# A change to a kernel

A Trainium2 kernel in Tile. Each change is traced through the code before it is run; then its result is given, and at the end why.

## The inputs

From the reference program:

~~~python
D_MODEL = 2048
BATCH = 1
SEQ = 512
DEPTH = 2
SB_HEADS = 8
SB_HEAD_DIM = 128
SB_WIDTH = SB_HEADS * SB_HEAD_DIM
POOL_WINDOWS = (2, 4, 8, 16)
POOL_GROUPS = len(POOL_WINDOWS)
POOL_WIDTH = D_MODEL - SB_WIDTH
POOL_GROUP_DIM = POOL_WIDTH // POOL_GROUPS
MIX_WIDTH = SB_WIDTH + POOL_WIDTH
EVEN_IN = 4 * SB_WIDTH + 2 * POOL_WIDTH
BLOCK_Q = 128
RWKV_HEAD_DIM = 64
RWKV_HEADS = D_MODEL // RWKV_HEAD_DIM
DECAY_LORA = 96
ICLR_LORA = 96
GN_EPS = 64e-5
L2_EPS = 1e-12
LN_EPS = 1e-5
DEEPNORM_ALPHA = (2 * DEPTH) ** 0.25
DEEPNORM_BETA = (8 * DEPTH) ** -0.25
N_EVEN = (DEPTH + 1) // 2
N_ODD = DEPTH // 2
kernel_name = "hybrid_stickbreak_pool_rwkv7"
_drawn_inputs = setup_inputs
def setup_inputs(seed: int = 0) -> dict:
    key = jax.random.key(seed)
    ks = list(jax.random.split(key, 32))
    f32 = jnp.float32
    def nrm(i, shape, scale):
        return scale * jax.random.normal(ks[i], shape, f32)
    def unif(i, shape, lo, hi):
        return jax.random.uniform(ks[i], shape, f32, lo, hi)
    D = D_MODEL
    H, N = RWKV_HEADS, RWKV_HEAD_DIM
    return {
        'x': nrm(0, (BATCH, SEQ, D), 1.0),
        'ev_w_in': nrm(1, (N_EVEN, D, EVEN_IN), D ** -0.5),
        'ev_w_pool': nrm(2, (N_EVEN, POOL_GROUPS, POOL_GROUP_DIM, POOL_GROUP_DIM), POOL_GROUP_DIM ** -0.5),
        'ev_pool_scale': 1.0 + nrm(3, (N_EVEN, POOL_WIDTH), 0.1),
        'ev_w_out': nrm(4, (N_EVEN, MIX_WIDTH, D), DEEPNORM_BETA * MIX_WIDTH ** -0.5),
        'od_mu': unif(5, (N_ODD, 6, D), 0.0, 1.0),
        'od_w_r': nrm(6, (N_ODD, D, D), D ** -0.5),
        'od_w_k': nrm(7, (N_ODD, D, D), D ** -0.5),
        'od_w_v': nrm(8, (N_ODD, D, D), D ** -0.5),
        'od_w_g': nrm(9, (N_ODD, D, D), D ** -0.5),
        'od_w0': unif(10, (N_ODD, D), -6.0, 1.0),
        'od_w1': nrm(11, (N_ODD, D, DECAY_LORA), D ** -0.5),
        'od_w2': nrm(12, (N_ODD, DECAY_LORA, D), 0.5 * DECAY_LORA ** -0.5),
        'od_a0': nrm(13, (N_ODD, D), 0.1),
        'od_a1': nrm(14, (N_ODD, D, ICLR_LORA), D ** -0.5),
        'od_a2': nrm(15, (N_ODD, ICLR_LORA, D), 0.5 * ICLR_LORA ** -0.5),
        'od_k_k': 0.85 + nrm(16, (N_ODD, D), 0.05),
        'od_k_a': 1.0 + nrm(17, (N_ODD, D), 0.05),
        'od_r_k': nrm(18, (N_ODD, H, N), 0.1),
        'od_gn_w': 1.0 + nrm(19, (N_ODD, D), 0.05),
        'od_gn_b': nrm(20, (N_ODD, D), 0.02),
        'od_w_o': nrm(21, (N_ODD, D, D), DEEPNORM_BETA * D ** -0.5),
        'ln_g': 1.0 + nrm(22, (DEPTH, D), 0.02),
        'ln_b': nrm(23, (DEPTH, D), 0.02),
    }
def setup_inputs(seed=0):
    import zlib
    import numpy as np
    out = dict(_drawn_inputs(seed))
    spreads = {}
    factors = {'ev_pool_scale': 4.506,
     'od_w1': 8.0,
     'od_w2': 8.0,
     'od_a0': 8.0,
     'od_k_k': 38.881,
     'od_k_a': 6.398,
     'od_gn_w': 7.106,
     'od_gn_b': 26.939}
    for name, (base, spread) in spreads.items():
        noise = np.random.default_rng([zlib.crc32(name.encode()), seed]).standard_normal(out[name].shape)
        drawn = base * np.exp(spread * noise) if base else spread * noise
        out[name] = __import__('jax').numpy.asarray(drawn.astype(out[name].dtype))
    for name, factor in factors.items():
        out[name] = (out[name] * factor).astype(out[name].dtype)
    return out
~~~

## The kernel

This version passes the check below. Parts that the changes do not touch are left out, as marked.

~~~python
import math
from contextlib import ExitStack
import concourse.bass as bass
import concourse.tile as tile
from concourse import mybir
from concourse.masks import make_identity
F32 = mybir.dt.float32
F32R = mybir.dt.float32r
I32 = mybir.dt.int32
AF = mybir.ActivationFunctionType
ALU = mybir.AluOpType
AX = mybir.AxisListType
PSUM = bass.MemoryType.PSUM
DRAM = bass.MemoryType.DRAM
P = 128
S = 512
D = 2048
NK = D // P
NT = S // P
ALPHA = 4.0 ** 0.25
LN_EPS = 1e-5
GN_EPS = 64e-5
L2_EPS = 1e-12
BIG = 1.0e30
PO, LA, VP, LV, GP, VJ = (13.5, 20), (8, 15), (21.5, 25), (16, 24.5), (0.5, 9), (5.5, 17)
Q14, A13, B13, A14, B14, A15, B15, Q15 = (0, 3), (0.5, 5.5), (6, 12), (0, 10), (3, 12), (0, 9), (0.5, 11.5), (0, 11.5)
class Kernel:
    def __init__(self, ctx, tc, ins, out):
        self.ctx, self.tc, self.nc = ctx, tc, tc.nc
        self.i = ins
        self.side = []
        self.out = out
    def pump(self):
        if self.side:
            self.side.pop(0)()
    def flush(self):
        while self.side:
            self.pump()
    def setup(self):
        nc, tc, ctx = self.nc, self.tc, self.ctx
        self.cst = ctx.enter_context(tc.tile_pool(name="cst", bufs=1))
        self.dram = ctx.enter_context(tc.tile_pool(name="dram", bufs=1, space=DRAM))
# ... lines 43 to 45 left out
        c.tile([P, 40], F32, name="pad0")
        ident = self.ident = c.tile([P, P], F32, name="ident")
        make_identity(nc, ident)
        self.eps = {}
        for e in (LN_EPS, GN_EPS):
            t = self.eps[e] = c.tile([P, 1], F32, name=f"eps{len(self.eps)}")
            nc.gpsimd.memset(t, e)
    def open_pools(self):
        tc = self.tc
        self.ps_ctx = self.ctx.enter_context(ExitStack())
        self.psg = self.ps_ctx.enter_context(tc.tile_pool(name="psg", bufs=4, space=PSUM))
        self.psa = self.ps_ctx.enter_context(tc.tile_pool(name="psa", bufs=4, space=PSUM))
        self.wctx = self.ctx.enter_context(ExitStack())
        self.wp = self.wctx.enter_context(tc.tile_pool(name="wp", bufs=3))
        self.ww = 1024
    def run(self):
        nc, tc = self.nc, self.tc
        self.setup()
        cp = self.lctx.enter_context(tc.tile_pool(name="cst1", bufs=1, side="right"))
        mixed, mix_ctx = self.layer0(cp)
        xhat_d = self.dram.tile([S, D], F32, name="xhat_d")
        x1_ctx = self.ctx.enter_context(ExitStack())
        xp = x1_ctx.enter_context(tc.tile_pool(name="x1", bufs=1))
        x1 = [xp.tile([P, S + 1], F32, name=f"x1_{k}") for k in range(NK)]
        for k in range(NK):
            nc.gpsimd.memset(x1[k][:, 0:1], 0.0)
        self.layer0_out(mixed, xhat_d, x1)
        mix_ctx.close()
        x1_d = self.dram.tile([S, D], F32, name="x1_d")
        mixed, y_d = self.layer1(x1, x1_ctx, xhat_d, x1_d)
        self.psg = self.ctx.enter_context(tc.tile_pool(name="psg1", bufs=4, space=PSUM))
        self.layer1_out(x1_d, mixed, y_d)
    def vectors(self):
# ... lines 79 to 103 left out
        with self.tc.tile_pool(name="vecs", bufs=len(groups)) as vp:
            for gi, (g, used) in enumerate(groups):
                t = vp.tile([P, P], F32, tag="vrow", name=f"vrow{gi}")
                for n, f, at, r in g:
                    nc.sync.dma_start(t[at:at + r, :], f)
                pt = self.psa.tile([P, 512], F32, tag="a", name=f"vps{gi}")
                nc.tensor.transpose(pt[:, :used], t[:used, :], self.ident[:used, :used])
                v = self.cst.tile([P, used], F32, name=f"vec{gi}")
# ... lines 112 to 114 left out
    def split(self, hi, lo, src, eng=None, parts=1):
        self.nc.scalar.copy(hi, src)
        n = src.shape[1] // parts
        for q in range(parts):
            sl = slice(q * n, q * n + n)
            (eng or self.nc.vector).tensor_sub(lo[:, sl], src[:, sl], hi[:, sl].bitcast(F32))
    def mm3(self, ps, ah, al, bh, bl, start, stop):
        mm = self.nc.tensor.matmul
        mm(ps, ah, bh, start=start, stop=False)
        mm(ps, ah, bl, start=False, stop=False)
        mm(ps, al, bh, start=False, stop=stop)
    def wunit(self, ap, a, b, pool=None, bufs=None, eng=None):
        pool = pool or self.wp
        ww = self.ww
        raw = self.wp.tile([P, ww], F32, tag="wraw", name="wraw", bufs=3)[:, :a * b].rearrange("p (a b) -> p a b", a=a)
        self.nc.sync.dma_start(raw, ap)
        kw = {"bufs": bufs} if bufs else {}
        hi = pool.tile([P, ww], F32R, tag="whi", name="whi", **kw)[:, :a * b].rearrange("p (a b) -> p a b", a=a)
        lo = pool.tile([P, ww], F32R, tag="wlo", name="wlo", **kw)[:, :a * b].rearrange("p (a b) -> p a b", a=a)
        self.split(hi, lo, raw, eng, a if eng else 1)
        return hi, lo
    def gemm_a(self, W, c0, xs, evac, kblocks=NK, feed=None):
        ps = [self.psg.tile([P, S], F32, tag="g", name=f"ga{n}") for n in range(2)]
# ... lines 138 to 155 left out
    def rsqrt(self, pool, v, eps, n, name, rows=P):
        nc = self.nc
        T = lambda tag, dt=F32: pool.tile([rows, n], dt, tag=tag, name=tag + name)
# ... lines 159 to 173 left out
    def rsqrt_eps(self, pool, v, eps, n, name, scale=1.0):
        nc = self.nc
        T = lambda tag: pool.tile([P, n], F32, tag=tag, name=tag + name, bufs=2)
# ... lines 177 to 190 left out
    def layer0(self, cp):
        nc, tc, i = self.nc, self.tc, self.i
        x = i["x"][0]
        W = i["ev_w_in"][0]
        xs_ctx = ExitStack()
        xp = xs_ctx.enter_context(tc.tile_pool(name="x0", bufs=1))
        xs = [xp.tile([P, 2, S], F32R, name=f"x0_{k}") for k in range(NK)]
        with tc.tile_pool(name="xload", bufs=2) as lp:
            for c in range(4):
                xc = lp.tile([P, NT, 512], F32, tag="xc", name="xc")
                nc.sync.dma_start(xc, x[:, c * 512:(c + 1) * 512].rearrange("(t p) d -> p t d", p=P))
                for kk in range(4):
                    pt = self.psa.tile([P, S], F32, tag="a", name="xT")
# ... lines 204 to 208 left out
        with tc.tile_pool(name="c1tmp", bufs=1) as tp:
            self.consts1(cp, tp)
        mixp_ctx = ExitStack()
        op = xs_ctx.enter_context(tc.tile_pool(name="o0", bufs=1))
        oh = [op.tile([P, S], F32, name=f"oh{h}") for h in range(8)]
        pl = xs_ctx.enter_context(tc.tile_pool(name="pl", bufs=1))
# ... lines 215 to 219 left out
        mp = mixp_ctx.enter_context(tc.tile_pool(name="mix0", bufs=1, side="right"))
        mixed = [mp.tile([P, 2, S], F32R, name=f"mixed{k}") for k in range(NK)]
# ... lines 222 to 232 left out
    def attention(self, ctx, W, xs, oh):
        nc, tc = self.nc, self.tc
        cp = ctx.enter_context(tc.tile_pool(name="attc", bufs=1))
        ap = ctx.enter_context(tc.tile_pool(name="att", bufs=1))
        nc.scalar.preload_act_table_set("natural_log_exp_and_others")
        msk = cp.tile([P, P], F32, name="msk")
        nc.gpsimd.memset(msk, 1.0)
        nc.gpsimd.affine_select(msk, msk, [[1, P]], ALU.is_gt, 0.0, base=0, channel_multiplier=-1)
        tmp = cp.tile([P, P], F32, name="atmp")
        tri = cp.tile([P, P], F32R, name="tri")
        ones = cp.tile([P, P], F32R, name="ones")
        mbig = cp.tile([P, P], F32R, name="mbig")
        idr = cp.tile([P, P], F32R, name="idr")
        tmp2 = cp.tile([P, P], F32, name="atmp2")
# ... lines 247 to 258 left out
        TOT = 1280
        qscale = float(128 ** -0.5)
        for hp in range(4):
            q, k, vT = {}, {}, {}
            def ev_q(n, ps):
                t = q[n] = ap.tile([P, 2, S], F32R, tag="q", name="q", bufs=2)
                nc.scalar.activation(t[:, 0, :], ps, AF.Copy, scale=qscale)
                nc.vector.scalar_tensor_tensor(t[:, 1, :], ps, qscale, t[:, 0, :].bitcast(F32), ALU.mult, ALU.subtract)
            def ev_k(n, ps):
                t = k[n] = ap.tile([P, 2, S], F32R, tag="k", name="k", bufs=2)
                self.split(t[:, 0, :], t[:, 1, :], ps)
            def ev_v(n, ps):
                t = vT[n] = ap.tile([P, S], F32, tag="vT", name="vT", bufs=2)
                nc.scalar.copy(t, ps)
# ... lines 273 to 281 left out
    def head(self, ap, q, k, vT, o, msk, tri, ones, mbig, idr, off, width, bank, bcol, boff, bw, TOT):
        nc = self.nc
        mm = nc.tensor.matmul
        vt = self.psa.tile([P, S], F32, tag="a", name="vt")
        for s in range(4):
            nc.tensor.transpose(vt[:, s * P:(s + 1) * P], vT[:, s * P:(s + 1) * P], self.ident)
        v = ap.tile([P, 2, S], F32R, tag="v", name="v", bufs=2)
        self.split(v[:, 0, :], v[:, 1, :], vt)
        z = [self.psa.tile([P, S], F32, tag="a", name=f"z{b}") for b in range(3)]
        e = ap.tile([P, TOT], F32, tag="e", name="e")
        sp = ap.tile([P, TOT], F32, tag="sp", name="sp")
# ... lines 293 to 296 left out
        zc = ap.tile([P, TOT], F32, tag="zc", name="zc")
# ... lines 298 to 306 left out
        sh = ap.tile([P, 2, TOT], F32R, tag="sh", name="sh")
        self.split(sh[:, 0, :], sh[:, 1, :], sp)
        yield
        inc = [self.psa.tile([P, S], F32, tag="a", name=f"inc{b}") for b in range(3)]
# ... lines 311 to 321 left out
        w = ap.tile([P, TOT], F32, tag="e", name="w")
        nc.scalar.activation(w, zc, AF.Exp)
        wh = ap.tile([P, 2, TOT], F32R, tag="sh", name="wh")
        self.split(wh[:, 0, :], wh[:, 1, :], w)
        yield
        po = self.psa.tile([P, S], F32, tag="a", name="po")
# ... lines 328 to 333 left out
    def gate(self, ap, ps, val, mixed):
        nc = self.nc
        th = ap.tile([P, S], F32, tag="th", name="th", bufs=2)
        nc.scalar.activation(th, ps, AF.Tanh, scale=0.5)
        nc.vector.scalar_tensor_tensor(th, th, 1.0, ps, ALU.add, ALU.mult)
        nc.vector.tensor_mul(th, th, val)
        self.split(mixed[:, 0, :], mixed[:, 1, :], th)
    def pooling(self, ap, W, xs):
        nc, tc = self.nc, self.tc
        rc = ap.tile([P, 16], F32, name="rc")
        for t in range(16):
            nc.gpsimd.memset(rc[:, t:t + 1], 1.0 / (t + 1))
        hs = ap.tile([P, 8], F32, name="hs")
        nc.vector.tensor_scalar(hs, self.vec["psc"], 0.5, None, ALU.mult)
        PAD = 16
        for g in range(4):
            win = 2 << g
            pd = {}
            def ev_u(n, ps):
                a = ap.tile([P, PAD + S], F32, tag="pa", name="pa")
                b = ap.tile([P, PAD + S], F32, tag="pb", name="pb")
                cc = ap.tile([P, PAD + S], F32, tag="pc", name="pc")
# ... lines 356 to 366 left out
                t = pd[n] = ap.tile([P, 2, S], F32R, tag="pd", name="pd", bufs=2)
# ... lines 368 to 371 left out
            for n in range(2):
                pm = self.psa.tile([P, S], F32, tag="a", name="pm")
# ... lines 374 to 376 left out
                t = ap.tile([P, S], F32, tag="ob", name="ob", bufs=2)
                nc.scalar.activation(t, pm, AF.Copy, scale=hs[:, 2 * g + n:2 * g + n + 1])
                yield t
    def proj_ln(self, ctx, W, mixed, residual, after, first=None, start=None):
        nc, tc = self.nc, self.tc
        rp = ctx.enter_context(tc.tile_pool(name="wres", bufs=1))
        sp = ctx.enter_context(tc.tile_pool(name="lns", bufs=1))
        st = [sp.tile([P, D], F32, name=f"s{t}") for t in range(NT)]
        stats = [sp.tile([P, 8, 6], F32, name=f"st{t}") for t in range(NT)]
        def unit(c0, k0, nk, w, pool=None, bufs=None):
            return self.wunit(W[k0 * P:(k0 + nk) * P, c0:c0 + w].rearrange("(k p) n -> p k n", p=P),
                              nk, w, pool, bufs)
        def evac(t, c0, w, ps):
            sl = st[t][:, c0:c0 + w]
            nc.vector.scalar_tensor_tensor(sl, residual(t, c0, w), ALPHA, ps, ALU.mult, ALU.add)
            for j in range(c0, c0 + w, 256):
                nc.vector.bn_stats(stats[t][:, j // 256, :], st[t][:, j:j + 256])
        def mms(ps, t, k, w, kk):
            tk = slice(t * P, (t + 1) * P)
            self.mm3b(ps, mixed[k][:, 0, tk], mixed[k][:, 1, tk], w[0][:, kk, :], w[1][:, kk, :], k == 0, k == NK - 1)
        for c0, wd in ((0, 512), (512, 512), (1024, 512), (1536, 256)):
# ... lines 398 to 402 left out
            ps = [self.psg.tile([P, 512], F32, tag="g", name=f"gb{t}")[:, :wd] for t in range(NT)]
# ... lines 404 to 420 left out
        for t in range(NT):
            ps = self.psg.tile([P, 512], F32, tag="g", name="gb")[:, :256]
# ... lines 423 to 425 left out
            mv = sp.tile([P, 2], F32, tag="mv", name="mv", bufs=2)
# ... lines 427 to 434 left out
    def mm3b(self, ps, ah, al, bh, bl, start, stop):
        mm = self.nc.tensor.matmul
        mm(ps, ah, bh, start=start, stop=False)
        mm(ps, al, bh, start=False, stop=False)
        mm(ps, ah, bl, start=False, stop=stop)
    def layer0_out(self, mixed, xhat_d, x1):
        nc, tc = self.nc, self.tc
        x = self.i["x"][0]
        with ExitStack() as ctx:
            xr = ctx.enter_context(tc.tile_pool(name="xres", bufs=2))
            def residual(t, c0, w):
                r = xr.tile([P, 512], F32, tag="xr", name="xr")[:, :w]
                nc.sync.dma_start(r, x[t * P:(t + 1) * P, c0:c0 + w])
                return r
            def after(t, sf, mean, rstd):
# ... lines 450 to 452 left out
                for c in range(4):
                    pt = self.psa.tile([P, 512], F32, tag="a", name="x1ps")
# ... lines 455 to 466 left out
    def consts1(self, cp, tp):
        nc = self.nc
        f = lambda n, w=P: tp.tile([P, w], F32, name="c1" + n)
        mk = self.mk = cp.tile([P, 192], F32, name="mk")
# ... lines 471 to 481 left out
        self.md = cp.tile([P, 64], F32, name="md")
        nc.vector.tensor_copy(self.md, t16)
        nc.vector.tensor_sub(t32, t32, t16)
        self.om = cp.tile([P, 2], F32, name="om")
        nc.vector.tensor_copy(self.om, t32[:, ::32])
        self.hm = cp.tile([P, 2], F32, name="hm")
# ... lines 488 to 493 left out
        self.qm = cp.tile([P, 2], F32, name="qm")
# ... lines 495 to 497 left out
        self.omu = cp.tile([P, 96], F32, name="omu")
        nc.vector.tensor_scalar(self.omu, self.vec["mu"], -1.0, 1.0, ALU.mult, ALU.add)
        self.pcs = cp.tile([P, 16, 8], F32, name="pcs")
        self.hv = {}
        for n in ("w0", "a0", "kk", "ka"):
            t = self.hv[n] = cp.tile([P, 16], F32, name="h" + n)
            nc.vector.tensor_scalar(t, self.vec[n], 0.5, None, ALU.mult)
        t = self.hv["oka"] = cp.tile([P, 16], F32, name="oka")
        nc.vector.tensor_scalar(t, self.vec["ka"], -0.5, 1.0, ALU.mult, ALU.add)
    def consts2(self, xp, kp):
        nc = self.nc
        f = lambda n, w=P: kp.tile([P, w], F32, tag="lng" if n == "bo" else "lnb", name="c2" + n)
# ... lines 510 to 513 left out
        self.bo = xp.tile([P, P], F32R, name="bor")
# ... lines 515 to 520 left out
        self.sel = kp.tile([P, 16, 32], F32R, name="selr")
        nc.vector.tensor_copy(self.sel.rearrange("p a b -> p (a b)"), sel)
        self.rst = xp.tile([P, 8, 64], F32, name="rst")
        nc.gpsimd.memset(self.rst, 1.0)
        nc.gpsimd.memset(self.rst[:, :, 0:1], 0.0)
    def mixes(self, mp, tp, x1, j, ks=range(NK), tag="mx", bufs=None):
        nc = self.nc
        for k in ks:
            m = mp.tile([P, 2, S], F32R, tag=tag, name=tag, **({"bufs": bufs} if bufs else {}))
            t = tp.tile([P, S], F32, tag="mxf", name="mxf", bufs=3)
            c = slice(j * 16 + k, j * 16 + k + 1)
            nc.scalar.activation(t, x1[k][:, 1:], AF.Copy, scale=self.omu[:, c])
            nc.vector.scalar_tensor_tensor(t, x1[k][:, :S], self.vec["mu"][:, c], t, ALU.mult, ALU.add)
            self.split(m[:, 0, :], m[:, 1, :], t)
            yield m
    def layer1(self, x1, x1_ctx, xhat_d, x1_d):
        nc, tc, i = self.nc, self.tc, self.i
        dr = self.dram
        k_d = dr.tile([16, P, S], F32, name="k_d")
        g_d = dr.tile([16, P, S], F32, name="g_d")
        rn_d = dr.tile([32, S], F32, name="rn_d")
        ar_d = dr.tile([16, P, 1024], F32, name="ar_d")
        bk_d = dr.tile([16, P, 1024], F32, name="bk_d")
        bc_d = dr.tile([16, P, S], F32, name="bc_d")
        m_d = self.m_d = dr.tile([16, P, S], F32, name="m_d")
        mp = self.lctx.enter_context(tc.tile_pool(name="mx", bufs=16, side="right"))
        hp = x1_ctx.enter_context(tc.tile_pool(name="lora", bufs=1))
        xp = x1_ctx.enter_context(tc.tile_pool(name="xx", bufs=1))
        tp = x1_ctx.enter_context(tc.tile_pool(name="l1t", bufs=1))
        def spill(dst, n, c, ps):
            t = tp.tile([P, S], F32, tag="sp", name="spill", bufs=2)
            nc.scalar.copy(t, ps)
            nc.sync.dma_start(dst[c], t)
            return t
        m, feed = [], self.mixes(mp, tp, x1, 2)
        hid, lps = {}, {}
        with tc.tile_pool(name="kph", bufs=1) as kp:
            self.consts2(xp, kp)
            ss = self.psa.tile([P, S], F32, tag="a", name="ssq")
            for nm in "wa":
                lps[nm] = self.psa.tile([P, S], F32, tag="a", name="lo" + nm)[:96, :]
            def ev_k(c, n, ps):
                p = 2 * c + n
                t = tp.tile([P, S], F32, tag="sp", name="spill", bufs=2)
# ... lines 565 to 567 left out
                sq = tp.tile([P, S], F32, tag="sp", name="sq", bufs=2)
                nc.scalar.activation(sq, ps, AF.Square, scale=self.vec["kk"][:, p:p + 1])
                sr = kp.tile([P, 2, S], F32R, tag="sqr", name="sqr", bufs=2)
                self.split(sr[:, 0, :], sr[:, 1, :], sq)
                def add():
                    for j in range(2):
                        nc.tensor.matmul(ss[:32, :], self.sel[:, p, :], sr[:, j, :],
                                         start=p == 0 and j == 0, stop=p == 15 and j == 1)
                self.side.append(add)
            ln = {}
            gate = [None, kp.tile([P, 1], F32, name="gate")]
            def token_layout(t, c):
                sl = slice(c * 512, c * 512 + 512)
                if t == 0:
                    for n, ap in (("g", i["ln_g"]), ("b", i["ln_b"])):
                        ln[n] = kp.tile([P, 512], F32, tag="ln" + n, name="ln" + n)
                        nc.sync.dma_start(ln[n], ap[0:1, sl].to_broadcast([P, 512]))
                r = kp.tile([P, 512], F32, tag="xr", name="xr", bufs=2)
                nc.sync.dma_start(r, xhat_d[t * P:(t + 1) * P, sl])
                nc.gpsimd.tensor_mul(r, r, ln["g"])
                nc.gpsimd.tensor_add(r, r, ln["b"])
                nc.sync.dma_start(x1_d[t * P:(t + 1) * P, sl], r)
            for c in range(8):
# ... lines 591 to 596 left out
                for nm, j, w in (("w", 1, i["od_w1"][0]), ("a", 4, i["od_a1"][0])):
# ... lines 598 to 600 left out
                    wr = kp.tile([P, 3, 96], F32, tag="l1r", name="l1r")[:, :nk]
                    nc.sync.dma_start(wr, w[ks[0] * P:(ks[-1] + 1) * P, :].rearrange("(k p) n -> p k n", p=P))
                    wh = kp.tile([P, 2, 3, 96], F32R, tag="l1h", name="l1h", bufs=2)[:, :, :nk]
                    self.split(wh[:, 0], wh[:, 1], wr)
                    def add(ks=ks, nm=nm, wh=wh, ml=list(self.mixes(kp, tp, x1, j, ks, "ml", 4))):
                        for kk, k in enumerate(ks):
                            self.mm3(lps[nm], wh[:, 0, kk, :], wh[:, 1, kk, :], ml[kk][:, 0, :], ml[kk][:, 1, :],
                                     k == 0, k == NK - 1)
                    self.side.append(add)
            for nm in "wa":
                assert not self.side[2:]
                h = hid[nm] = hp.tile([96, 2, S], F32R, name="hid" + nm)
                if nm == "w":
                    t = tp.tile([96, S], F32, tag="sp", name="th", bufs=2)
# ... lines 615 to 619 left out
            def ev_r(p, ps):
                pool, bufs = (tp, 2) if p in (0, 1, 12, 13) else (gp, 5)
                rt[p] = pool.tile([P, S], F32, tag="pr", name="pr", bufs=bufs)
                nc.scalar.copy(rt[p], ps)
# ... lines 624 to 627 left out
            for h in range(2):
                sl = slice(h * 256, h * 256 + 256)
                sm = kp.tile([32, 256], F32, tag="ssm", name="ssm")
# ... lines 631 to 634 left out
        with tc.tile_pool(name="gph", bufs=1) as gp:
            prs = {}
            def prep(p):
                prs[p] = self.prep(gp, p, rt[p], hid, k_d, rn_d, ar_d, bk_d, bc_d)
                next(prs[p])
# ... lines 640 to 646 left out
            def ev_g(c, n, ps):
                th = tp.tile([P, S], F32, tag="sp", name="gth", bufs=2)
                nc.scalar.activation(th, ps, AF.Tanh, scale=0.5)
                nc.vector.scalar_tensor_tensor(th, th, 1.0, ps, ALU.add, ALU.mult)
                nc.sync.dma_start(g_d[2 * c + n], th)
# ... lines 652 to 656 left out
        swp = self.lctx.enter_context(tc.tile_pool(name="swp", bufs=2, side="right"))
        ld_ctx = self.ctx.enter_context(ExitStack())
        ld = ld_ctx.enter_context(tc.tile_pool(name="ld", bufs=1, side="right"))
# ... lines 660 to 672 left out
    def prep(self, tp, p, r, hid, k_d, rn_d, ar_d, bk_d, bc_d):
        nc, i = self.nc, self.i
        CE = math.exp(-0.5) / 2
        T = lambda tag, name, shape=(P, S), bufs=1: tp.tile(list(shape), F32, tag=tag, name=name, bufs=bufs)
# ... lines 677 to 685 left out
        w2h = tp.tile([96, 2, 2, P], F32R, tag="w2h", name="w2h")
        self.split(w2h[:, 0], w2h[:, 1], w2)
        pre = []
        for j, nm in enumerate("wa"):
            ps = self.psa.tile([P, S], F32, tag="a", name="pre" + nm)
# ... lines 691 to 696 left out
        L = T("pL", "pL")
# ... lines 698 to 704 left out
        AR, BK = T("pAR", "pAR", (P, 8, 2, 64)), T("pBK", "pBK", (P, 8, 2, 64))
# ... lines 706 to 717 left out
        rk = tp.tile([P, 2, S], F32R, tag="sqr", name="rkr", bufs=2)
        self.split(rk[:, 0, :], rk[:, 1, :], r)
        yield
        pb = self.psa.tile([P, S], F32, tag="a", name="pb")
# ... lines 722 to 726 left out
    def scan(self, ctx, xv, first, mp, ld, ar_d, bk_d, bc_d, g_d, m_d):
        nc, tc, i = self.nc, self.tc, self.i
        mm = nc.tensor.matmul
        po = ctx.enter_context(tc.tile_pool(name="po", bufs=2, space=PSUM))
        pc = ctx.enter_context(tc.tile_pool(name="pc", bufs=2, space=PSUM))
        pv = ctx.enter_context(tc.tile_pool(name="pv", bufs=1, space=PSUM))
        pa = ctx.enter_context(tc.tile_pool(name="pa", bufs=2, space=PSUM))
        pi = ctx.enter_context(tc.tile_pool(name="pi", bufs=1, space=PSUM))
        y_d = self.dram.tile([NT, P, S], F32, name="y_d")
        st = ctx.enter_context(tc.tile_pool(name="set", bufs=3))
        tp = ctx.enter_context(tc.tile_pool(name="stmp", bufs=1))
# ... lines 738 to 740 left out
        aux = lambda n: pa.tile([P, S], F32, tag="a", name=n)
        uc = tp.tile([P, 16, 16], F32, name="uc")
        nc.gpsimd.memset(uc, 0.0)
        nc.gpsimd.memset(uc.rearrange("p a b -> p (a b)")[:, ::17], 1.0)
        nd2 = tp.tile([P, 16, 32], F32, name="nd2")
        nc.gpsimd.memset(nd2, 0.0)
        xsb = [tp.tile([P, 2, 64], F32, name=f"xs{j}") for j in range(2)]
        Ms = [tp.tile([P, 2, 64], F32, name=f"M{j}") for j in range(4)]
        q1z = tp.tile([P, 8, 64], F32, name="q1z")
# ... lines 750 to 753 left out
        def vproj(p):
            unit = lambda k0: self.wunit(
                Wv[k0 * P:(k0 + 4) * P, p * P:(p + 1) * P].rearrange("(k p) n -> p k n", p=P), 4, P,
                eng=nc.gpsimd if p > 1 else None)
            ws = first if p == 0 else [unit(0)]
            ps = pv.tile([P, S], F32, tag="v", name="vps")
            for k in range(NK):
                if k % 4 == 0:
                    wh, wl = ws.pop(0)
                    if k + 4 < NK and not ws:
                        ws.append(unit(k + 4))
                self.mm3(ps, wh[:, k % 4, :], wl[:, k % 4, :], xv[k][:, 0, :], xv[k][:, 1, :], k == 0, k == NK - 1)
                if k % 2 and k < NK - 1:
                    yield
            vT = sets[p]["vT"] = tp.tile([P, S], F32, tag="vT", name="vT")
            nc.scalar.copy(vT, ps)
            yield
        def gprod(p):
            s = sets[p]
            AR = s["AR"] = ld.tile([P, 8, 2, 64], F32, tag="AR", name="AR", bufs=4)
            nc.sync.dma_start(AR.rearrange("p a b c -> p (a b c)"), ar_d[p])
            BK = ld.tile([P, 8, P], F32, tag="BK", name="BK")
            nc.sync.dma_start(BK.rearrange("p a b -> p (a b)"), bk_d[p])
            yield
            Z = s["Z"] = [st.tile([P, 8, P], F32, tag=f"Z{h}", name=f"Z{h}", bufs=4) for h in range(2)]
            for b in range(2):
                g = [aux("g").rearrange("p (c n) -> p c n", c=4) for _ in range(2)]
                for c in range(4):
                    for h in range(2):
                        mm(g[h][:, c, :], BK[half[h], 4 * b + c, :],
                           AR[half[h], 4 * b + c].rearrange("p a b -> p (a b)"), start=True, stop=True)
                    if c == 1:
                        yield
                for h in range(2):
                    mk = self.mk[:, 64 * (p % 2):64 * (p % 2) + P]
                    nc.vector.tensor_mul(Z[h][:, 4 * b:4 * b + 4, :], g[h], mk.unsqueeze(1).to_broadcast([P, 4, P]))
                yield
            BT = s["BT"] = st.tile([P, 8, P], F32, tag="BT", name="BT")
            for b in range(2):
                g = aux("bt")
                for c in range(4):
                    nc.tensor.transpose(g[:, c * P:(c + 1) * P], BK[:, 4 * b + c, :], self.ident)
                nc.scalar.copy(BT[:, 4 * b:4 * b + 4, :], g.rearrange("p (c n) -> p c n", c=4))
                yield
        def vprep(p):
            s = sets[p]
            bv = s["bv"] = tp.tile([P, S], F32, tag="bv", name="bv", bufs=3)
            nc.sync.dma_start(bv, bc_d[p])
            for q in range(4):
                nc.gpsimd.tensor_mul(bv[:, q * P:q * P + P], s["vT"][:, q * P:q * P + P], bv[:, q * P:q * P + P])
            RS = s["RS"] = st.tile([P, 8, 2, 64], F32, tag="RS", name="RS", bufs=3)
            nc.gpsimd.memset(RS[half[p % 2]], 0.0)
            yield
            g = aux("vt")
            for t in range(4):
                nc.tensor.transpose(g[:, t * P:(t + 1) * P], s["vT"][:, t * P:(t + 1) * P], self.ident)
            g5 = g.rearrange("p (t h n) -> p t h n", t=4, h=2)
            for par, rows in ((0, lo), (1, hi)):
                nc.scalar.copy(RS[half[1 - p % 2], par::2], g5[rows])
            yield
        def lanes(p):
            for q in range(4):
                r, c = slice(32 * q, 32 * q + 32), slice(32 * (q % 2), 32 * (q % 2) + 32)
                b = slice(64 * (p % 2) + c.start, 64 * (p % 2) + c.stop)
                nc.gpsimd.tensor_mul(nd2[r, :, :16].rearrange("p t (b c) -> p c b t", b=2),
                                     sets[p]["Z"][q // 2][b, :, b].rearrange("p c (b t) -> p c b t", b=2),
                                     self.md[b, c].rearrange("p (b t) -> p b t", b=2)
                                     .unsqueeze(1).to_broadcast([32, 8, 2, 16]))
            lt = tp.tile([P, 16, 32], F32, tag="i3", name="lt")
            nc.vector.transpose(lt.rearrange("p a b -> p (a b)"), nd2.rearrange("p a b -> p (a b)"))
            la = tp.tile([P, 16, 16], F32, tag="i4", name="la")
            nc.vector.tensor_add(la, lt[:, :, :16], lt[:, :, 16:])
            pr = tp.tile([P, 16, 16], F32, tag="i5", name="pr")
            yield
            for t in range(1, 16):
                q = pr[:, :t, :t]
                nc.vector.tensor_mul(q, uc[:, :t, :t], la[:, t, :t].unsqueeze(1).to_broadcast([P, t, t]))
                nc.vector.tensor_reduce(uc[:, :t, t], q, AX.X, ALU.add)
                yield
            U = sets[p]["U"] = st.tile([P, 8, 64], F32, tag="U", name="U", bufs=3)
            DT = sets[p]["DT"] = tp.tile([P, 8, 64], F32, tag="DT", name="DT")
            e = tp.tile([P, 16, 2, 16], F32, tag="i3", name="e")
            for h in range(2):
                nc.scalar.activation(e[:, :, h, :], uc, AF.Copy, scale=self.hm[:, h:h + 1])
            tb = tp.tile([P, 16, 32], F32, tag="i0", name="tb")
            nc.vector.transpose(tb.rearrange("p a b -> p (a b)"), e.rearrange("p a h b -> p (a h b)"))
            for h in range(2):
                nc.scalar.activation(DT[:, :, 32 * h:32 * h + 32].rearrange("p c (b t) -> p c b t", b=2),
                                     tb[:, :, :16].rearrange("p t (b c) -> p c b t", b=2),
                                     AF.Copy, scale=self.qm[:, h:h + 1])
            yield
            nc.vector.transpose(U.rearrange("p a b -> p (a b)"), DT.rearrange("p a b -> p (a b)"))
            yield
        def levels(p):
            U, DT = (sets[p][n] for n in ("U", "DT"))
            ev = lambda t: t.rearrange("p c (b z t) -> p c b z t", b=2, z=2)[:, :, :, 0, :]
            od = lambda t: t.rearrange("p c (b z t) -> p c b z t", b=2, z=2)[:, :, :, 1, :]
            b2 = lambda g: g.rearrange("p c (b t) -> p c b t", b=2)
            N1 = tp.tile([P, 8, 64], F32, tag="N1", name="N1")
            Z, own, odd = sets[p]["Z"], p % 2, 64 * (p % 2)
            nc.scalar.copy(N1[half[1 - own]], Z[1 - own][half[own], :, odd:odd + 64])
            N = [N1, N1]
            N[own] = Z[own][:, :, odd:odd + 64]
            yield
            def prod(name, L, R, K=0, n=64, m=0):
                g = pi.tile([P, 8, 32], F32, tag="i", name=name)
                for c in range(8):
                    for h in range(2):
                        kr, mr = slice(64 * h + K, 64 * h + K + n), slice(64 * h + m, 64 * h + m + n)
                        mm(g[mr, c, :], L[h][kr, c, 64 - n:64] if L is N else L[kr, c], R[kr, c], start=True, stop=True)
                return g
            g = b2(prod("q1", N, ev(DT)))
            for b in range(2):
                nc.scalar.activation(q1z[:, :, 32 * b:32 * b + 16], g[:, :, b, :], AF.Copy, scale=self.om[:, b:b + 1])
            yield
            g = pi.tile([P, 8, 32], F32, tag="i", name="c1")
            for c in range(8):
                for h in range(2):
                    mm(g[64 * h:64 * h + 48, c, :], q1z[half[h], c, :48], od(U)[half[h], c], start=True, stop=True)
            for h in range(2):
                r = slice(64 * h, 64 * h + 48)
                nc.vector.tensor_add(od(U)[r], od(U)[r], b2(g)[r])
            UT = tp.tile([P, 8, 32], F32, tag="UT", name="UT")
            nc.vector.transpose(UT, U[:, :, :32])
            yield
            g = prod("q2", N, UT, 0, 32, 32)
            q2 = tp.tile([P, 8, 32], F32, tag="q2", name="q2")
            for h in range(2):
                r = slice(64 * h + 32, 64 * h + 64)
                nc.scalar.copy(q2[r], g[r])
            yield
            g = prod("c2", q2, U[:, :, 32:], 32, 32, 0)
            for h in range(2):
                r = slice(64 * h, 64 * h + 32)
                nc.vector.tensor_add(U[r, :, 32:], U[r, :, 32:], g[r])
            yield
        def chain(p):
            s = sets[p]
            AR, RS, U, BT, Z = (s[n] for n in ("AR", "RS", "U", "BT", "Z"))
            O = s["O"] = tp.tile([P, 4, 2, 64], F32, tag="O", name="O", bufs=3)
            own = p % 2
            a, r = half[own], half[1 - own]
            M = None
            for c in range(8):
                xo = pc.tile([P, 2, 64], F32, tag="c", name="xo")
# ... lines 899 to 910 left out
                sa = po.tile([P, 2, 64], F32, tag="o", name="sa")
# ... lines 912 to 915 left out
                if c < 7:
                    s1 = po.tile([P, 64], F32, tag="o", name="s1")
# ... lines 918 to 920 left out
                    if c:
                        m0 = tp.tile([P, 2, 64], F32, tag="m0", name="m0", bufs=2)
# ... lines 923 to 936 left out
                M = Mn
                yield True
        def post(p):
            s = sets[p]
            gt = tp.tile([P, S], F32, tag="ldg", name="ldg")
            nc.sync.dma_start(gt, g_d[p])
            O = s["O"].rearrange("p t h n -> p (t h) n")
            sm = tp.tile([P, 8], F32, tag="gs", name="gs")
# ... lines 945 to 948 left out
            sq = tp.tile([P, 8, 64], F32, tag="pt", name="gsq")
# ... lines 950 to 955 left out
            yield
            g = aux("ot")
            for t in range(4):
                nc.tensor.transpose(g[:, t * P:(t + 1) * P], s["O"][:, t].rearrange("p h n -> p (h n)"), self.ident)
            m = tp.tile([P, S], F32, tag="pt", name="gm")
            nc.scalar.activation(m, g, AF.Identity, scale=self.vec["gw"][:, p:p + 1], bias=self.vec["gb"][:, p:p + 1])
# ... lines 962 to 966 left out
            else:
                t = mixed[p] = mp.tile([P, 2, S], F32R, tag="mx", name="mixed")
                self.split(t[:, 0, :], t[:, 1, :], m)
            yield
        ys = {}
        wo = {}
        def units(*ks):
            for k in ks:
                tag = "AR,Z0,Z1,AR,Z0,Z1,BT,RS,AR,Z0,Z1,BT,RS,BK,AR,Z0".split(",")[k]
                pool = ld if tag in ("AR", "BK") else st
                w = pool.tile([P, 2, S], F32R, tag=tag, name="wo", bufs=1 if k == 13 else 4 if tag[-1] in "R01" and tag != "RS" else 3)
                raw = self.wp.tile([P, S], F32, tag="wraw", name="wraw", bufs=3)
                nc.sync.dma_start(raw, Wo[k * P:(k + 1) * P, 0:512])
                self.split(w[:, 0, :], w[:, 1, :], raw)
                if k not in mixed:
                    kk = [q for q in (k, k + 1) if q < 13]
                    ml = ld.tile([P, 2, S], F32, tag="BK", name="ml")
                    for n, q in enumerate(kk):
                        nc.sync.dma_start(ml[:, n, :], m_d[q])
                        mixed[q] = mp.tile([P, 2, S], F32R, tag="mx", name="mixed")
                        self.split(mixed[q][:, 0, :], mixed[q][:, 1, :], ml[:, n, :])
                wo[k] = w
                yield
        def project(*tks):
            for t, k in tks:
                if t not in ys:
                    pool, tag = ((pv, "v"), (pa, "a"), (pi, "i"), (po, "o"))[t]
                    ys[t] = pool.tile([P, S], F32, tag=tag, name=f"y{t}")
                tk = slice(t * P, (t + 1) * P)
                self.mm3b(ys[t], mixed[k][:, 0, tk], mixed[k][:, 1, tk], wo[k][:, 0, :], wo[k][:, 1, :], k == 0, k == NK - 1)
                yield
        def both(*ks):
            return [(t, k) for k in ks for t in range(2)]
        def run(*gens):
            for g in gens:
                for _ in g:
                    pass
        todo = []
        def plan(base, g, n, a, b):
            todo.extend((base + a + (b - a) * q / n, len(todo), g) for q in range(n))
        def slot(at, chains):
            todo.sort(key=lambda x: x[0])
            for q in range(12):
                live = list(chains)
                with tc.high_priority(offset=400):
                    while live:
                        live = [c for c in live if not next(c)]
                while todo and todo[0][0] < at + q + 1:
                    next(todo.pop(0)[2])
        def hurry(g):
            while True:
                with tc.high_priority(offset=400):
                    if next(g, g) is g:
                        return
                yield
        def plan_pair(base, q, skip=0):
            gp = gprod(q)
            next(gp)
            plan(base, gp, 6, *GP)
            plan(base, hurry(lanes(q)) if q == 15 else lanes(q), 18, *LA)
            plan(base, hurry(levels(q)) if q == 15 else levels(q), 5, *LV)
            plan(base, vproj(q), 8, *VJ)
            plan(base, vprep(q), 2, *VP)
        v, gp = vproj(0), gprod(0)
        next(gp)
        for q in range(3):
            next(v)
        run(gp)
        la = lanes(0)
        for q in range(16):
            next(la)
            if q % 2:
                next(v, None)
        g1, v = gprod(1), vproj(1)
        next(g1)
        run(la)
        for q in range(6):
            next(g1)
            if q % 2:
                next(v)
        run(vprep(0))
        la, l0 = lanes(1), levels(0)
        for q in range(10):
            if q % 2 == 0:
                next(l0, None)
            if q < 6:
                next(la)
            if q % 2:
                next(v)
        run(l0)
        plan(-12, la, 12, 12, LA[1])
        plan(-12, levels(1), 5, *LV)
        plan(-12, vprep(1), 2, *VP)
        A = None
        for p in range(-1, 16):
# ... lines 1062 to 1064 left out
            if 0 <= p < 15:
                plan(at, post(p), 6, *PO)
            if p == 13:
                plan(at, units(0, 1, 2), 3, *A13)
                plan(at, project(*both(0, 1, 2)), 6, *B13)
            if p == 14:
                plan(at, units(3, 4, 5, 6, 7), 5, *A14)
                plan(at, project(*both(3, 4, 5, 6, 7)), 10, *B14)
                plan(at, project(*[(2, k) for k in range(3)]), 3, *Q14)
            if p == 15:
                plan(at, units(8, 9, 10, 11, 12, 13), 6, *A15)
                plan(at, project(*both(8, 9, 10, 11, 12, 13)), 12, *B15)
                plan(at, project(*[(2, k) for k in range(3, 10)]), 7, *Q15)
            B = chain(p + 1) if p < 15 else None
            slot(at, [c for c in (A, B) if c])
            A = B
        assert not todo
        g = post(15)
        for _ in range(4):
            next(g)
        run(units(14, 15), project(*[(2, k) for k in range(10, 14)], *[(3, k) for k in range(8)]))
        next(g)
        run(project(*[(3, k) for k in range(8, 14)], *[(t, 14) for t in range(NT)]), g, project(*[(t, 15) for t in (3, 0, 1, 2)]))
        for t in (3, 0, 1, 2):
            y = tp.tile([P, S], F32, tag="bv" if t < 3 else "vT", name="y", bufs=3 if t < 3 else 1)
            nc.scalar.copy(y, ys[t])
            nc.sync.dma_start(y_d[t], y)
        return mixed, y_d
    def layer1_out(self, x1_d, mixed, y_d):
        nc, tc, i = self.nc, self.tc, self.i
        with ExitStack() as ctx:
            rp = ctx.enter_context(tc.tile_pool(name="res1", bufs=6))
            rp.tile([P, 112], F32, name="pad1", bufs=1)
            wp = ctx.enter_context(tc.tile_pool(name="wp1", bufs=2))
            bv = {}
            def start(c0):
                if c0 == 1024:
                    self.wp, self.ww = wp, 1024
                    for n, ap in (("g1", i["ln_g"][1:2]), ("b1", i["ln_b"][1:2])):
                        t = bv[n] = rp.tile([P, D], F32, name="ln" + n, bufs=1)
                        nc.sync.dma_start(t, ap.to_broadcast([P, D]))
            def residual(t, c0, w):
                r = rp.tile([P, 512], F32, tag="xr", name="xr")[:, :w]
                nc.sync.dma_start(r, x1_d[t * P:(t + 1) * P, c0:c0 + w])
                return r
            def after(t, sf, mean, rstd):
# ... lines 1111 to 1118 left out
                nmr = rp.tile([P, 1], F32, tag="nmr", name="nmr", bufs=2)
# ... lines 1120 to 1130 left out
            def first(t):
                y = rp.tile([P, 512], F32, tag="y", name="y", bufs=2)
                nc.sync.dma_start(y, y_d[t])
                return y
            self.proj_ln(ctx, i["od_w_o"][0], mixed, residual, after, first, start)
def build(tc, ins, out):
    with ExitStack() as ctx:
        k = Kernel(ctx, tc, ins, out)
        k.run()
_INS = ["x", "ev_w_in", "ev_w_pool", "ev_pool_scale", "ev_w_out", "od_mu", "od_w_r", "od_w_k", "od_w_v", "od_w_g",
        "od_w0", "od_w1", "od_w2", "od_a0", "od_a1", "od_a2", "od_k_k", "od_k_a", "od_r_k", "od_gn_w", "od_gn_b",
        "od_w_o", "ln_g", "ln_b"]
def kernel(**inputs):
# ... lines 1144 to 1148 left out
    for name in _INS:
        a = np.ascontiguousarray(inputs[name])
        arrays[f"in_{name}"] = a
        aps[name] = nc.dram_tensor(f"in_{name}", a.shape, mybir.dt.from_np(a.dtype), kind="ExternalInput").ap()
    out = nc.dram_tensor("out_0", (1, S, D), F32, kind="ExternalOutput").ap()
# ... lines 1154 to 1158 left out
~~~

## The check

Each version is built for the chip and then run in the instruction-level simulator with its race detector on. The run must end, and the outputs must be finite and agree with the reference within bounds. A version can fail by a data race, a semaphore race, a deadlock, NaN or inf, wrong values, a read of memory that it has not written, or a refusal by the build. The simulator fills memory that was never written with NaN and refuses most reads of bytes that still belong to an earlier tile. Tile gives a tile its slot at its first write; tiles of one tag take their slots in the order in which the code first writes them, while other ready work may be reordered; a deadlock over slots is found when the kernel is built.

## Change 1, to the kernel above

~~~diff
--- before.py
+++ after.py
@@ -22,8 +22,8 @@
 GN_EPS = 64e-5
 L2_EPS = 1e-12
 BIG = 1.0e30
-PO, LA, VP, LV, GP, VJ = (13.5, 20), (8, 15), (21.5, 25), (16, 24.5), (0.5, 9), (5.5, 17)
-Q14, A13, B13, A14, B14, A15, B15, Q15 = (0, 3), (0.5, 5.5), (6, 12), (0, 10), (3, 12), (0, 9), (0.5, 11.5), (0, 11.5)
+PO, LA = (13.5, 20), (4.5, 17)
+Q14, A13, B13, A14, B14, A15, B15, Q15 = (0.5, 3), (0.5, 5.5), (6, 12), (0, 10), (3, 12), (0, 9), (0.5, 11.5), (0, 11.5)
 class Kernel:
     def __init__(self, ctx, tc, ins, out):
         self.ctx, self.tc, self.nc = ctx, tc, tc.nc
@@ -763,7 +763,7 @@
                     if k + 4 < NK and not ws:
                         ws.append(unit(k + 4))
                 self.mm3(ps, wh[:, k % 4, :], wl[:, k % 4, :], xv[k][:, 0, :], xv[k][:, 1, :], k == 0, k == NK - 1)
-                if k % 2 and k < NK - 1:
+                if k < NK - 1:
                     yield
             vT = sets[p]["vT"] = tp.tile([P, S], F32, tag="vT", name="vT")
             nc.scalar.copy(vT, ps)
@@ -775,6 +775,13 @@
             BK = ld.tile([P, 8, P], F32, tag="BK", name="BK")
             nc.sync.dma_start(BK.rearrange("p a b -> p (a b)"), bk_d[p])
             yield
+            BT = s["BT"] = st.tile([P, 8, P], F32, tag="BT", name="BT", bufs=4)
+            for b in range(2):
+                g = aux("bt")
+                for c in range(4):
+                    nc.tensor.transpose(g[:, c * P:(c + 1) * P], BK[:, 4 * b + c, :], self.ident)
+                nc.scalar.copy(BT[:, 4 * b:4 * b + 4, :], g.rearrange("p (c n) -> p c n", c=4))
+                yield
             Z = s["Z"] = [st.tile([P, 8, P], F32, tag=f"Z{h}", name=f"Z{h}", bufs=4) for h in range(2)]
             for b in range(2):
                 g = [aux("g").rearrange("p (c n) -> p c n", c=4) for _ in range(2)]
@@ -787,13 +794,6 @@
                 for h in range(2):
                     mk = self.mk[:, 64 * (p % 2):64 * (p % 2) + P]
                     nc.vector.tensor_mul(Z[h][:, 4 * b:4 * b + 4, :], g[h], mk.unsqueeze(1).to_broadcast([P, 4, P]))
-                yield
-            BT = s["BT"] = st.tile([P, 8, P], F32, tag="BT", name="BT")
-            for b in range(2):
-                g = aux("bt")
-                for c in range(4):
-                    nc.tensor.transpose(g[:, c * P:(c + 1) * P], BK[:, 4 * b + c, :], self.ident)
-                nc.scalar.copy(BT[:, 4 * b:4 * b + 4, :], g.rearrange("p (c n) -> p c n", c=4))
                 yield
         def vprep(p):
             s = sets[p]
@@ -974,7 +974,7 @@
             for k in ks:
                 tag = "AR,Z0,Z1,AR,Z0,Z1,BT,RS,AR,Z0,Z1,BT,RS,BK,AR,Z0".split(",")[k]
                 pool = ld if tag in ("AR", "BK") else st
-                w = pool.tile([P, 2, S], F32R, tag=tag, name="wo", bufs=1 if k == 13 else 4 if tag[-1] in "R01" and tag != "RS" else 3)
+                w = pool.tile([P, 2, S], F32R, tag=tag, name="wo", bufs=1 if k == 13 else 3 if tag == "RS" else 4)
                 raw = self.wp.tile([P, S], F32, tag="wraw", name="wraw", bufs=3)
                 nc.sync.dma_start(raw, Wo[k * P:(k + 1) * P, 0:512])
                 self.split(w[:, 0, :], w[:, 1, :], raw)
@@ -1019,31 +1019,31 @@
                     if next(g, g) is g:
                         return
                 yield
+        def at_(base, g, *where):
+            todo.extend((base + x, len(todo), g) for x in where)
         def plan_pair(base, q, skip=0):
             gp = gprod(q)
             next(gp)
-            plan(base, gp, 6, *GP)
+            at_(base, gp, 1.6, 1.7, 3.1, 3.2, 4.1, 4.2)
             plan(base, hurry(lanes(q)) if q == 15 else lanes(q), 18, *LA)
-            plan(base, hurry(levels(q)) if q == 15 else levels(q), 5, *LV)
-            plan(base, vproj(q), 8, *VJ)
-            plan(base, vprep(q), 2, *VP)
+            at_(base, hurry(levels(q)) if q == 15 else levels(q), 17.5, 18.1, 21.1, 22.1, 24.1)
+            at_(base, vproj(q), *[x + 0.1 * n + 0.1 for x, m in ((5, 3), (7, 2), (8, 3), (11, 3), (13, 2), (14, 3)) for n in range(m)])
+            at_(base, vprep(q), 17.4, 19.5)
         v, gp = vproj(0), gprod(0)
         next(gp)
-        for q in range(3):
+        for q in range(7):
             next(v)
         run(gp)
         la = lanes(0)
         for q in range(16):
             next(la)
-            if q % 2:
-                next(v, None)
+            next(v, None)
         g1, v = gprod(1), vproj(1)
         next(g1)
         run(la)
         for q in range(6):
             next(g1)
-            if q % 2:
-                next(v)
+            next(v)
         run(vprep(0))
         la, l0 = lanes(1), levels(0)
         for q in range(10):
@@ -1051,12 +1051,11 @@
                 next(l0, None)
             if q < 6:
                 next(la)
-            if q % 2:
-                next(v)
+            next(v)
         run(l0)
         plan(-12, la, 12, 12, LA[1])
-        plan(-12, levels(1), 5, *LV)
-        plan(-12, vprep(1), 2, *VP)
+        at_(-12, levels(1), 17.5, 18.1, 21.1, 22.1, 24.1)
+        at_(-12, vprep(1), 17.4, 19.5)
         A = None
         for p in range(-1, 16):
             at = 12 * (p + 1)
~~~

### Trace

1. Hunks in diff order.
   - The constants `LV, VP, GP, VJ` go; `LA` becomes (4.5, 17); `Q14` starts at 0.5.
   - `vproj` yields after every k below 15.
   - `gprod` moves the `BT` block ahead of `Z`; tag `BT` goes from the pool's 3 slots to 4.
   - `units` gives tag `BT` `bufs=4`; `RS` stays 3, AR/Z0/Z1 stay 4, and k == 13 stays 1.
   - `at_` puts generator steps at fixed times, and `plan_pair` uses it.
   - The prologue counts of `next(v)` change, and pair 1's `levels` and `vprep` use `at_`.

2. Step counts, since one `next` too many raises StopIteration.
   - `vproj`: 15 yields for k = 0..14 plus one after `nc.scalar.copy(vT, ps)` is 16. The `at_` list has 3+2+3+3+2+3 = 16.
   - `vproj(0)`: 7 plus up to 16 calls of `next(v, None)`, so it finishes at the ninth.
   - `vproj(1)`: 6 in the `g1` loop plus 10 in the last is exactly 16.
   - `gprod`: 1 load, 2 for BT, 4 for Z is 7; one `next` and six times.
   - `lanes` 1+15+1+1 = 18; `levels` 5; `vprep` 2. All match, and `hurry` yields once per inner step.

3. Time base. Pair 1 has base -12 and chain 1 enters at p = 0, `at` = 12. Pair q therefore has base 12(q-2) if the left-out call keeps that spacing, and chain q starts at base+24 and lasts two slots, to base+48. A slot makes 12 calls per chain with no default, so a chain must supply 24 true yields over 8 chunks.

4. BT slots. BT(q) is first written at base+1.6 and, with four slots, takes BT(q-4)'s. Chain q-4 ends at 12(q-4)+24 = base, so the old readers are emitted before the new writer. In `units`, k = 6 follows BT(15) and takes BT(12)'s slot, chain 12 ending at 168 while the write comes after 180. k = 11 takes BT(13)'s, ending at 180, with its write after 192. Both declarations say 4, so the counts agree.

5. The moved block reads `BK`, loaded before the first yield, and `self.ident`; the ScalarE copy from PSUM into SBUF is a legal fp32 read. BK has one slot: its last reader is now the Z matmuls, emitted by base+4.2, and the next BK load comes with the following pair. `aux` has two slots; a Z half holds both between 3.1 and 3.2, or 4.1 and 4.2. Post steps fall at 1.5, 2.58, 3.67, 4.75, 5.83, 6.92 modulo 12, `vprep` transposes at 7.5. None cuts into either interval.

6. Does `lanes` overlap its neighbour on `uc`, `nd2`, `DT` and the i-tags? Steps run from 4.5 to 4.5+12.5·17/18 = 16.31; the next pair's begin at 16.5. Closed for regular pairs.
   Pair 1 differs: its 12 remaining steps run to -12+12+5·11/12 = 4.58, and pair 2 starts at 4.5. The late step is only `nc.vector.transpose(U..., DT...)`. Its predecessor at 4.17 already emitted the reads of `uc`, `e` and `tb`. Pair 2's first step writes `nd2`, `lt` and `la`, never `uc` or `DT`; `uc` is first touched at 5.19. No live data is overwritten.

7. Input order. Z is complete at 4.2, and `lanes` reads it at 4.5. U is written at 16.31 and `levels` begins at 17.5; DT is read at 18.1, while the next DT write is near 27.6. vT(q) is written at 14.3 and read at 17.4 and 19.5. vT(q+1) comes at 26.3, and the next `vproj` takes the `pv` bank at 17.1. RS(q) at 17.4 takes RS(q-3)'s slot, whose chain ended at base+12. U(q) likewise.

8. Could `bv` deadlock? It has three slots, and `vprep(q)` loads at base+17.4. Post q-3 runs its six steps from base+13.5 to base+18.92, and its use of `bv` would be left out. If it reads in its last steps, the load precedes that read in code. The load would then wait for the slot, but post q-3's `gt` load and its first step are already emitted at 13.5. Its ot transpose needs O(q-3) and an `aux` slot, neither made from bv(q). vT(q) stays held meanwhile, its next writer being at 26.3. No edge returns, so other ready work releases the slot.

9. Does chain q read U before the last `levels` step? That step, at base+24.1, runs after the chain's first quantum, as the slot calls chains first. The earlier plan ended at 16+8.5·4/5 = 22.8, so this is a new exposure. `sa` follows a left-out part after `xo`. Step 3 gives three true yields a chunk if they are evenly spread, and the next quantum is emitted after 24.1. If U is read only from `sa` onward, the order holds; the yield itself is left out, so this remains the open risk.

10. PSUM `pi` has one bank. `levels(15)` has base 156 and takes tag `i` for c2 at 180.1; `ys[2]`, which keeps that bank to the end, is now first written at 180.5. The changed `Q14` closes what would have been a slot deadlock at 180.0. `ys[0]` takes `v` at 174, after `vproj(15)` ends at 170.3. `ys[1]` leaves one `aux`, enough for the single tiles of `vprep(15)` and the posts.

11. Space, bytes per partition. mx 65536; swp 14336 if `ww` is 512 there; ld 20480. st: Z 32768, BT 16384, RS 12288, U 6144 = 67584. Printed stmp tiles: uc 1024, nd2 2048, xs 1024, Ms 2048, q1z 2048, vT 2048, bv 6144, i3/i4/i5/i0 6144, DT 2048, N1 2048, UT and q2 2048, O 6144, m0 1024, ldg 2048, pt 2048 = 39936. Together 207872. Constants come to roughly 4.1 KB, near 212000 against about 208 KiB usable (the Trainium skill's SBUF page). It fits narrowly; left-out small tiles prevent an exact total.

12. The counts, slots and banks agree, and `Q14` moved in step with the later `levels`. The riskiest access is the chain's first U read against the 24.1 step, supported but not proved by the quantum count. Second is the added 4096 bytes of BT in a nearly full SBUF. No printed line produces a failure, so the forecast is a pass.

Verdict before the run: it passes the check (chance of passing: 80 in 100).

### Result

The version passed the check. It also gave the right result on a Trainium2 chip.

## Why change 1 passed

A near version deadlocked:

~~~text
DeadlockException: Deadlock detected!
Tile ldg_18221 (needed by I-18222, InstDMACopy from kernel.py::942) is waiting for a slot of tag 'ldg' (without tag= or offset=, a tile's tag is its name) of pool 'stmp' (bufs=1); all of that tag's slots are held by ldg_17955.
Tile c2_17927 (needed by I-17928, InstMatmult from kernel.py::863) is waiting for a slot of tag 'i' of pool 'pi' (bufs=1); all of that tag's slots are held by y2_17923.
Tile ml_18261 (needed by I-18262, InstDMACopy from kernel.py::985) is waiting for a slot of tag 'BK' of pool 'ld' (bufs=1); all of that tag's slots are held by ml_18200.
[cut]
~~~

From that version to this one:

~~~diff
--- before.py
+++ after.py
@@ -24,5 +24,5 @@
 BIG = 1.0e30
 PO, LA = (13.5, 20), (4.5, 17)
-Q14, A13, B13, A14, B14, A15, B15, Q15 = (0, 3), (0.5, 5.5), (6, 12), (0, 10), (3, 12), (0, 9), (0.5, 11.5), (0, 11.5)
+Q14, A13, B13, A14, B14, A15, B15, Q15 = (0.5, 3), (0.5, 5.5), (6, 12), (0, 10), (3, 12), (0, 9), (0.5, 11.5), (0, 11.5)
 class Kernel:
     def __init__(self, ctx, tc, ins, out):
~~~

The easiest break is the single slot of `pi` (`bufs=1`, tag `i`). Every `levels` product takes it, and so does `ys[2]`, which project keeps accumulating until `k == NK - 1`.

With `at_(base, hurry(levels(q)) if q == 15 else levels(q), 17.5, 18.1, 21.1, 22.1, 24.1)` and base 156, the c2 step of pair 15 falls at 180.1. The old `LV` plan put it at 156 + 22.8 = 178.8, ahead of a `Q14` start at 180.0.

`Q14` now starts at 0.5, so `y2` is first written at 180.5. The todo list is sorted, so c2 is written first and its slot is freed.

The near version keeps 0. There `y2` takes the slot at 180.0, and the message says so: c2 waits for tag `i`, "held by y2_17923". The rule, from the check's text, is that tiles of one tag take slots in the order of their first writes. `y2` can finish only after `mixed[15]`, which comes from `post(15)` and so from `chain(15)`, which takes the U that c2 completes: a cycle. The `ldg` and `ml` waits are likely consequences; the message does not order them.

The trace in hindsight. No step's conclusion proved false. Step 3's "12 calls per chain" is loose: `while live:` calls each chain until it yields a true value, so a slot takes 12 true yields, and its 24 over two slots stands. Step 10 decided it: 180.1 for c2 against 180.5 for `y2`, with 180.0 named as the deadlock, which the near run confirms. The other counts recomputed in steps 2 to 7 hold. The 207872 bytes in step 11 add up, but the list of printed `stmp` tiles misses `gs` (`[P, 8]`, 32 bytes). The pass settles three doubts: the first U read against the 24.1 step (step 9), the `bv` slot (step 8) and the space (step 11). Step 9 rested on left-out `chain` lines, step 8 on left-out `post` lines, step 11 on guessed constants and `ww`, and step 3 on an assumed pair spacing. The separate chip run gave the right result.

To carry over. When a change retimes steps that share a one-slot tag with a long-lived accumulator, recompute the time of the last short-lived tile and check that the accumulator's first write comes after it. Do this above all where the accumulator's end depends on that tile.
